# A change to a kernel

A Trainium2 kernel in Tile. Each change is traced through the code before it is run; then its result is given, and at the end why.

## The inputs

From the reference program:

~~~python
D_MODEL = 1024
BATCH = 1
SEQ = 512
DEPTH = 1
GRID_W = 64
CTX_LEN = 256
D_MIX = D_MODEL
D_POOL = D_MIX // 2
POOL_WINDOWS = (2, 4, 8, 16)
POOL_GW = D_POOL // len(POOL_WINDOWS)
D_ATTN = D_MIX - D_POOL
NA_HEADS = 8
NA_HEAD_DIM = D_ATTN // NA_HEADS
NA_KH_MAX = 8
NA_KW = 16
D_IN = D_POOL + 3 * D_ATTN
PEER_HEADS = 8
PEER_NKEYS = 128
PEER_N_EXPERTS = PEER_NKEYS * PEER_NKEYS
PEER_TOPK = 16
PEER_DKEY = 256
PEER_TOKEN_BLOCK = 128
N_MOD = 6
EPS = 1e-6
kernel_name = 'hybrid_pool_natten_peer_dit_layer'
_drawn_inputs = setup_inputs
def setup_inputs(seed: int = 0) -> dict:
    key = jax.random.key(seed)
    ks = jax.random.split(key, 18)
    f32 = jnp.float32
    D = D_MODEL
    def nrm(k, shape, s):
        return jax.random.normal(k, shape, f32) * s
    return {
        'x': nrm(ks[0], (BATCH, SEQ, D), 1.0),
        'c': nrm(ks[1], (BATCH, D), 1.0),
        'ctx': nrm(ks[2], (BATCH, CTX_LEN, D), 1.0),
        'c_ctx': nrm(ks[3], (D,), 1.0),
        'ada_w': nrm(ks[4], (DEPTH, D, N_MOD * D), 0.5 * D ** -0.5),
        'ada_b': nrm(ks[5], (DEPTH, N_MOD * D), 0.01),
        'norm1_g': 1.0 + nrm(ks[6], (DEPTH, D), 0.05),
        'w_in': nrm(ks[7], (DEPTH, D, D_IN), D ** -0.5),
        'pool_w': nrm(ks[8], (DEPTH, len(POOL_WINDOWS), POOL_GW, POOL_GW), POOL_GW ** -0.5),
        'pool_scale': 1.0 + nrm(ks[9], (DEPTH, D_POOL), 0.1),
        'na_rpb': nrm(ks[10], (DEPTH, NA_HEADS, 2 * NA_KH_MAX - 1, 2 * NA_KW - 1), 0.2),
        'w_out': nrm(ks[11], (DEPTH, D_MIX, D), D_MIX ** -0.5),
        'norm2_g': 1.0 + nrm(ks[12], (DEPTH, D), 0.05),
        'peer_wq': nrm(ks[13], (DEPTH, D, PEER_HEADS * PEER_DKEY), D ** -0.5),
        'peer_keys': nrm(ks[14], (DEPTH, PEER_HEADS, 2, PEER_NKEYS, PEER_DKEY // 2), (PEER_DKEY // 2) ** -0.5),
        'peer_u': nrm(ks[15], (DEPTH, PEER_N_EXPERTS, D), D ** -0.5),
        'peer_v': nrm(ks[16], (DEPTH, PEER_N_EXPERTS, D), 0.5),
        'final_g': 1.0 + nrm(ks[17], (D,), 0.05),
    }
def setup_inputs(seed=0):
    import zlib
    import numpy as np
    out = dict(_drawn_inputs(seed))
    spreads = {}
    factors = {'ctx': 2.667, 'ada_b': 4.277, 'norm1_g': 4.156, 'na_rpb': 8.0, 'norm2_g': 2.827}
    for name, (base, spread) in spreads.items():
        noise = np.random.default_rng([zlib.crc32(name.encode()), seed]).standard_normal(out[name].shape)
        drawn = base * np.exp(spread * noise) if base else spread * noise
        out[name] = jnp.asarray(drawn.astype(out[name].dtype))
    for name, factor in factors.items():
        out[name] = (out[name] * factor).astype(out[name].dtype)
    return out
~~~

## The kernel

This version passes the check below. Parts that the changes do not touch are left out, as marked.

~~~python
from contextlib import ExitStack
import concourse.bass as bass
import concourse.tile as tile
from concourse import mybir
F32 = mybir.dt.float32
F32R = mybir.dt.float32r
BF = mybir.dt.bfloat16
F16 = mybir.dt.float16
I32 = mybir.dt.int32
U32 = mybir.dt.uint32
AF = mybir.ActivationFunctionType
OP = mybir.AluOpType
AX = mybir.AxisListType
P = 128
D = 1024
KC = D // P
SEQ = 512
CTX = 256
H = 8
NK = 128
TOPK = 16
# ... lines 22 to 33 stand in the diff
GSCALE = 32768.0
WCH = 4
SIZES = [16 // (a + 1) for a in range(16)]
STARTS = [sum(SIZES[:a]) for a in range(16)]
NCAND = sum(SIZES)
WINDOWS = (2, 4, 8, 16)
def build(tc, A, out, taps=None):
    nc = tc.nc
    es = ExitStack()
    with es:
        _build(tc, nc, es, A, out, taps or {})
def _build(tc, nc, es, A, out, taps):
    PS = bass.MemoryType.PSUM
    persist = es.enter_context(tc.tile_pool(name="persist", bufs=1))
    stream = es.enter_context(tc.tile_pool(name="stream", bufs=1))
    dram = es.enter_context(tc.tile_pool(name="dram", bufs=1, space=bass.MemoryType.DRAM))
    ps1 = es.enter_context(tc.tile_pool(name="ps1", bufs=2, space=PS))
# ... lines 51 to 53 left out
    act = nc.scalar.activation
    def mm3(o, lh, ll, rh, rl, start, stop):
        nc.tensor.matmul(o, lh, rh, start=start, stop=False)
        nc.tensor.matmul(o, lh, rl, start=False, stop=False)
        nc.tensor.matmul(o, ll, rh, start=False, stop=stop)
    def split(x, hi, lo):
        act(hi, x, AF.Copy)
        nc.vector.tensor_sub(lo, x, hi.bitcast(F32))
    dma_engines = [nc.sync]
    def load_raw(src, eng=None):
# ... lines 64 to 73 stand in the diff
    nc.sync.dma_start(small, A["small"])
    g1T, g2T, psc, adab = small[:, 0:8], small[:, 8:16], small[:, 16:20], small[:, 20:68]
    edge, ccr, identf = small[:, 68:132], small[:, 132:148], small[:, 148:276]
    mhalf = persist.tile([P, 8], F32, name="mhalf")
    nc.vector.memset(mhalf, -0.5)
    xq = [persist.tile([P, D], F32, name=f"xq{t}") for t in range(4)]
    front = ExitStack()
    fp = front.enter_context(tc.tile_pool(name="front", bufs=1))
    psf = front.enter_context(tc.tile_pool(name="psf", bufs=2, space=PS))
    modT = fp.tile([P, 48, 2], F32, name="modT")
    cc = fp.tile([P, KC, 2], F32, name="cc")
    ccf = cc.rearrange("p k c -> p (k c)")
    et = fp.tile([P, 16], F32, name="et")
    act(et, ccr, AF.Exp, scale=-1.0)
# ... lines 88 to 90 left out
    ones = persist.tile([P, P], F32, name="ones")
    nc.vector.memset(ones, 1.0)
    def load_ada(c, kp):
        t = stream.tile([P, 2, D], F32, tag="raw", name="awr", bufs=3)
        nc.sync.dma_start(t, A["ada"][c, kp])
        return t
    def ada_dve(c, pool, tag, bufs):
        acc = pool.tile([P, D], F32, tag=tag, name="aacc", bufs=bufs)
        for kp in range(4):
            w = load_ada(c, kp)
            for j in range(2):
                k = 2 * kp + j
                if k == 0:
                    nc.vector.tensor_scalar(acc, w[:, j, :], cc[:, k, 0:1], None, op0=OP.mult)
                else:
                    nc.vector.scalar_tensor_tensor(acc, w[:, j, :], cc[:, k, 0:1], acc, op0=OP.mult, op1=OP.add)
        return acc
    def ada_col(c, acc):
        pt = ps1.tile([P, 512], F32, tag="p1", name="pcol")
        for k in range(KC):
            nc.tensor.matmul(pt[:, k:k + 1], acc[:, k * P:(k + 1) * P], ones[:, 0:1], start=True, stop=True)
        nc.vector.tensor_add(modT[:, 8 * c:8 * c + 8, 0], pt[:, 0:8], adab[:, 8 * c:8 * c + 8])
    def ada_row(c, acc, row, pool):
        for n in range(2):
            b = pool.tile([1, 512], F32, tag="pr" if pool is fp else "cand", name="brow", bufs=3 if pool is fp else 1)
            hs = slice(n * 512, (n + 1) * 512)
            nc.scalar.dma_start(b, A["ada_b"][c:c + 1, hs])
            nc.vector.tensor_add(acc[0:1, hs], acc[0:1, hs], b)
            pt = ps1.tile([P, 512], F32, tag="p1", name="prow")
            nc.tensor.matmul(pt, ones, acc[:, n * 512:(n + 1) * 512], start=True, stop=True)
            act(row[:, n * 512:(n + 1) * 512], pt, AF.Copy)
    ws = {}
    cxt = []
    def ld_x(t):
        nc.sync.dma_start(xq[t], A["x"][t * P:(t + 1) * P, :])
    def ld_c(t):
        c_ = fp.tile([P, D], F32, tag="cx", name="cx", bufs=2)
        nc.sync.dma_start(c_, A["ctx"][t * P:(t + 1) * P, :])
        cxt.append(c_)
    VNA = fp.tile([P, 6, 512], F32, name="vn")
    VN = [VNA[:, t, :] for t in range(6)]
    QZ = [fp.tile([P, 2, SEQ], F32, name=f"qz{j}") for j in range(4)]
    hhi = persist.tile([P, KC, SEQ], F32R, tag="hhi", name="hhi")
    hlo = persist.tile([P, KC, SEQ], F32R, tag="hlo", name="hlo")
# ... lines 135 to 140 left out
    for c, kp in ((0, 0), (1, 0), (0, 1), (1, 1), (0, 2), (0, 3), (1, 2)):
        if c == 0:
            ws[c, kp] = stream.tile([P, 2, D], F32, tag="wlo" if kp % 2 else "whi", name="aw0", bufs=2)
        else:
            ws[c, kp] = stream.tile([P, 2, D], F32, tag="raw", name="aw1", bufs=3)
        nc.sync.dma_start(ws[c, kp], A["ada"][c, kp])
    def rstd_of(x, pool):
        st = pool.tile([P, 2], F32, tag="st", name="st", bufs=4)
        scr = pool.tile([P, D], BF, tag="pool", name="sq", bufs=3)
        act(scr, x, AF.Square, accum_out=st[:, 0:1])
# ... lines 151 to 175 stand in the diff
        dg = fp.tile([P, 4, P], F32, tag="pr", name="dg", bufs=3)
        rs = [rstd_of(x, fp) for x in tiles]
        for t, r in enumerate(rs):
            nc.vector.tensor_scalar(dg[:, t, :], identf, r, None, op0=OP.mult)
        return dg
    def raw_T(tiles, dg, raw_of, runs, ks):
        for k in ks:
            pt = psf.tile([P, 512], F32, tag="TOS"[k % 3], name="pT")
            for t, x in enumerate(tiles):
                nc.tensor.matmul(pt[:, t * P:(t + 1) * P], x[:, k * P:(k + 1) * P], dg[:, t, :], start=True, stop=True)
            for dst, src in runs:
                if len(tiles) == 4:
                    act(dst(raw_of(k)), src(pt), AF.Copy)
                else:
                    nc.vector.tensor_copy(dst(raw_of(k)), src(pt))
    def modulate(raw_of, e, hi, lo):
        for k in range(KC):
            r = raw_of(k)
            act(r, r, AF.Identity, bias=modT[:, k, e:e + 1], scale=am1[:, k, e:e + 1])
            nc.vector.tensor_copy(hi[:, k, :], r)
            nc.vector.tensor_sub(lo[:, k, :], r, hi[:, k, :].bitcast(F32))
    craw = VNA[:, 0:4, :].rearrange("p a (b c) -> p (a b) c", c=CTX)
    c_of = lambda k: craw[:, k, :]
    x_of = lambda k: QZ[k // 2][:, k % 2, :]
    xruns = [(lambda t: t[:, 64:448], lambda p: p[:, 0:384]),
             (edges, lambda p: p[:, 384:512].rearrange("p (a c) -> p a c", c=64))]
    dgc = diag(cxt)
    raw_T(cxt, dgc, c_of, [(lambda t: t, lambda p: p[:, :CTX])], range(KC))
    dgx = diag(xq)
    acc0 = fp.tile([P, 2, D], F32, tag="m8", name="aacc2", bufs=2)
    pts = [ps1.tile([P, 512], F32, tag="p1", name="pada") for _ in range(2)]
    def ada0(kp, e):
        for j in range(2):
            k = 2 * kp + j
            if k == 0:
                nc.vector.tensor_scalar(acc0[:, e, :], ws[0, kp][:, j, :], cc[:, k, e:e + 1], None, op0=OP.mult)
            else:
                nc.vector.scalar_tensor_tensor(acc0[:, e, :], ws[0, kp][:, j, :], cc[:, k, e:e + 1], acc0[:, e, :],
                                               op0=OP.mult, op1=OP.add)
# ... lines 215 to 220 left out
    def mod_col(e):
        pt = psf.tile([P, 512], F32, tag="TO"[e], name="pcol2")
        for k in range(KC):
            nc.tensor.matmul(pt[:, k:k + 1], acc0[:, e, k * P:(k + 1) * P], ones[:, 0:1], start=True, stop=True)
        return lambda: nc.vector.tensor_add(modT[:, 0:8, e], pt[:, 0:8], adab[:, 0:8])
    raw_T(xq, dgx, x_of, xruns, range(0, 4))
# ... lines 227 to 229 left out
    w_raw = load_raw(A["w_in"][4])
    ws[1, 3] = fp.tile([P, 2, D], F32, tag="m8", name="aw1", bufs=2)
    for e in range(2):
        nc.sync.dma_start(ws[1, 3][:, e, :], A["ada"][1, 3][:, e, :])
    raw_T(xq, dgx, x_of, xruns, range(4, 6))
# ... lines 235 to 237 left out
    raw_T(xq, dgx, x_of, xruns, range(6, 8))
# ... lines 239 to 242 left out
    w_first = load_split(None, w_raw)
    ada1(3)
    mod_col(0)()
    rows = [fp.tile([2, 512], F32, tag="pr", name="arow", bufs=3) for _ in range(2)]
    pt = psf.tile([P, 512], F32, tag="O", name="pada2")
    act(rows[0], pts[0][0:2, :], AF.Copy)
    nc.vector.tensor_copy(rows[1], pts[1][0:2, :])
    for k in range(KC):
        nc.tensor.transpose(pt[:, 2 * k:2 * k + 2], rows[k // 4][:, (k % 4) * P:(k % 4 + 1) * P], identf[0:2, 0:2])
    nc.vector.tensor_add(modT[:, 8:16, :], pt[:, 0:16].rearrange("p (a c) -> p a c", c=2),
                         adab[:, 8:16][:, :, None].to_broadcast([P, 8, 2]))
    am1 = fp.tile([P, KC, 2], F32, name="am1")
    nc.vector.scalar_tensor_tensor(am1, modT[:, 8:16, :], 1.0, g1T[:, :, None].to_broadcast([P, KC, 2]),
                                   op0=OP.add, op1=OP.mult)
    mod1 = mod_col(1)
    chi = fp.tile([P, KC, CTX], F32R, tag="m8", name="chi", bufs=2)
    clo = fp.tile([P, KC, CTX], F32R, tag="m8", name="clo", bufs=2)
    modulate(x_of, 0, hhi, hlo)
    mod1()
    w_next = load_split(A["w_in"][5])
    modulate(c_of, 1, chi, clo)
    KT = [fp.tile([P, SEQ + CTX], F32, name=f"kT{j}") for j in range(4)]
    for j in range(4):
        nc.vector.memset(QZ[j][64:128, 0, :], 0.0)
        nc.vector.memset(QZ[j][0:64, 1, :], 0.0)
    xps = []
    g1row = persist.tile([P, D], F32, tag="row", name="g1row")
# ... lines 270 to 276 stand in the diff
            for n in range(2):
                hs = slice(n * 512, (n + 1) * 512)
                b = fp.tile([1, 512], F32, tag="pr", name="brow5", bufs=3)
                nc.sync.dma_start(b, A["ada_b"][5:6, hs])
                pt = ps1.tile([P, 512], F32, tag="p1", name="prow5")
                nc.tensor.matmul(pt[0:1, :], ones[:, 0:1], acc[:, hs], start=True, stop=True)
                nc.vector.tensor_add(b, b, pt[0:1, :])
                nc.sync.dma_start(g2_dram[:, hs], b)
        else:
            ada_col(c, acc)
# ... lines 287 to 340 stand in the diff
        nc.scalar.dma_start(pw, A["pool_w"][g])
        s = fp.tile([P, 528], F32, tag="pool", name="pl", bufs=3)
        nc.vector.tensor_add(s[:, 1:528], x[:, 0:527], x[:, 1:528])
        lo_, hi_ = 1, 528
        step = 1
        while step * 2 < w:
            s2 = fp.tile([P, 528], F32, tag="pool", name="pl", bufs=3)
            a, b = lo_ + step, hi_ - step
            nc.vector.tensor_add(s2[:, a:b], s[:, a - step:b - step], s[:, a + step:b + step])
            s, lo_, hi_, step = s2, a, b, step * 2
        hw = w // 2
        nc.vector.tensor_mul(s[:, 8:8 + hw], s[:, 8:8 + hw], edge[:, g * 16:g * 16 + hw])
        nc.vector.tensor_mul(s[:, 520 - hw:520], s[:, 520 - hw:520], edge[:, g * 16 + 8:g * 16 + 8 + hw])
        po = fp.tile([P, 512], F32, tag="pool", name="po", bufs=3)
        sv = s[:, 8:520].rearrange("p (r c) -> p c r", c=64)
        xv = x[:, 8:520].rearrange("p (r c) -> p c r", c=64)
        pv = po.rearrange("p (c r) -> p c r", r=8)
        for d0, s0, n in ((0, 8, 48), (48, 0, 8), (56, 56, 8)):
            nc.vector.scalar_tensor_tensor(pv[:, d0:d0 + n, :], sv[:, s0:s0 + n, :], 1.0 / w, xv[:, s0:s0 + n, :],
# ... lines 360 to 369 stand in the diff
    def ld_bias(n):
        if n < len(steps):
            b, h = steps[n]
            if b in (0, 3):
                nc.sync.dma_start(BIA[:, h, :], A["bias"][h, b // 3])
                act(BIA[:, h, :], BIA[:, h, :], AF.Copy, scale=-1.0)
    sums, ops = {}, {}
    def scores(b, h):
        kt, qs = KT[h // 2], QZ[h // 2][:, h % 2, b * P:(b + 1) * P]
        sp = psf.tile([P, 512], F32, tag="S", name="ps")
        if b < 3:
            nc.tensor.matmul(sp[:, 0:256], qs, kt[:, b * P:b * P + 256], start=True, stop=True)
            kb = [b, b + 1, 4, 5]
        else:
            nc.tensor.matmul(sp[:, 0:128], qs, kt[:, 0:P], start=True, stop=True)
            nc.tensor.matmul(sp[:, 128:256], qs, kt[:, 384:512], start=True, stop=True)
            kb = [0, 3, 4, 5]
        nc.tensor.matmul(sp[:, 256:512], qs, kt[:, SEQ:SEQ + CTX], start=True, stop=True)
        if h == 0:
            sums[b] = fp.tile([P, 2, H], F32, tag="sums", name="sums", bufs=2)
        pr = fp.tile([P, 512], F32, tag="pr", name="pr", bufs=3)
        st = fp.tile([P, 1], F32, tag="ast", name="ast", bufs=6)
        halves = lambda z: z.rearrange("p (a n) -> p a n", n=256)
        nc.vector.tensor_tensor_reduce(halves(pr), halves(sp), BIA[:, h::H - h, :], op0=OP.add, op1=OP.min,
# ... lines 394 to 399 stand in the diff
            nc.tensor.transpose(tp[:, j * P:(j + 1) * P], pr[:, j * P:(j + 1) * P], identf)
        pT = fp.tile([P, 528], F32, tag="pool", name="pT", bufs=3)[:, :512]
        act(pT, tp, AF.Copy)
        return b, h, pT, kb
    def values(b, h, pT, kb):
        if h == 0:
            ops[b] = psf.tile([P, 512], F32, tag="O", name="op")
        hs = slice(h * 64, (h + 1) * 64)
        for j in range(4):
            nc.tensor.matmul(ops[b][:, hs], pT[:, j * P:(j + 1) * P], VN[kb[j]][:, hs], start=j == 0, stop=j == 3)
    def normalise(b):
        nc.vector.reciprocal(sums[b][:, 1, :], sums[b][:, 0, :])
        ob = fp.tile([P, 528], F32, tag="xp", name="ob", bufs=4)[:, :512]
        heads = lambda z: z.rearrange("p (h d) -> p h d", d=64)
        nc.vector.tensor_mul(heads(ob), heads(ops[b]), sums[b][:, 1, :, None].to_broadcast([P, H, 64]))
        return ob
    def mix(b, ob):
        pt = ps1.tile([P, 512], F32, tag="p1", name="pmix")
        for j in range(4):
            nc.tensor.transpose(pt[:, j * P:(j + 1) * P], ob[:, j * P:(j + 1) * P], identf)
        dst = slice(b * P, (b + 1) * P)
        src = pt.rearrange("p (k q) -> p k q", q=P)
        act(mixh[:, 4:8, dst], src, AF.Copy)
        nc.vector.tensor_sub(mixl[:, 4:8, dst], src, mixh[:, 4:8, dst].bitcast(F32))
# ... lines 424 to 430 stand in the diff
        pt = ps1.tile([P, 512], F32, tag="p1", name="po")
        for k in range(KC):
            mm3(pt[:, :256], mixh[:, k, ts_], mixl[:, k, ts_],
                whi[:, k, :], wlo[:, k, :], k == 0, k == KC - 1)
# ... lines 435 to 452 stand in the diff
            q2.append(turn(*q1.pop(0)))
        if len(q2) > 1 or (n >= NS4 and q2):
            b, h, pT, kb = q2.pop(0)
            values(b, h, pT, kb)
            if h == H - 1:
                q3.append((b, n, normalise(b)))
        if q3 and (n > q3[0][1] or n >= NS4):
            b, _, ob = q3.pop(0)
            mix(b, ob)
# ... lines 462 to 469 stand in the diff
        tap(f"x1_{t}", xq[t])
    srcs = [A["wq"][n] for n in range(8)] + [A["u4"][n] for n in range(NK // 2)]
    raws, parts = {}, {}
    def ld(n):
        if n < len(srcs):
            raws[n] = load_raw(srcs[n])
    def sp_hi(n):
        if n < len(srcs):
            hi = stream.tile([P, KC, 256], F32R, tag="whi", name="whi", bufs=2)
            act(hi, raws[n], AF.Copy)
            parts[n] = [hi, None]
    def sp_lo(n):
        if n < len(srcs):
            lo = stream.tile([P, KC, 256], F32R, tag="wlo", name="wlo", bufs=2)
            nc.vector.tensor_sub(lo, raws.pop(n), parts[n][0].bitcast(F32))
            parts[n][1] = lo
    for n in range(3):
        ld(n)
    sp_hi(0)
    sp_lo(0)
# ... lines 490 to 501 stand in the diff
    ctx_manual = es.enter_context(tc.manual_schedule())
    w_dram = dram.tile([NTB, P, NK, TW], F32, name="w_dram")
    a_dram = dram.tile([NAHEAD // 2, P, 2, TD], F32, name="a_dram")
    def prod(n, half, cols):
        whi, wlo = parts[n]
        cs = slice(half * P, half * P + P)
        pt = ps1.tile([P, 512], F32, tag="p1", name="pa")
        for k in range(KC):
            mm3(pt[:, :cols], whi[:, k, cs], wlo[:, k, cs], hhi[:, k, :cols], hlo[:, k, :cols], k == 0, k == KC - 1)
        return pt
    route = ExitStack()
    kp = route.enter_context(tc.tile_pool(name="route", bufs=1))
    psk = route.enter_context(tc.tile_pool(name="psk", bufs=2, space=PS))
    rank = kp.tile([P, 32], F32, name="rank")
    nc.sync.dma_start(rank, A["rank"])
# ... lines 517 to 522 left out
    TBS = (3, 0, 1, 2)
# ... lines 524 to 526 left out
    def wq_unit(hp):
        if hp % 2 == 0:
            keyt[hp // 2] = qp.tile([P, 2, NK], F32, tag="keys", name="keys", bufs=4)
            nc.sync.dma_start(keyt[hp // 2], A["keys"][:, hp:hp + 2, :])
        pt = prod(hp // 2, hp % 2, SEQ)
        qts[hp] = qp.tile([P, SEQ], F32, tag="qT", name="pqT", bufs=8)
        act(qts[hp], pt, AF.Copy)
# ... lines 534 to 544 left out
    def topk_unit(q, t):
        sp = psk.tile([P, 512], F32, tag="S", name="psc")
        for j in range(4):
            hp = 4 * q + j
            nc.tensor.matmul(sp[:, j * P:(j + 1) * P], qts[hp][:, t * P:(t + 1) * P], keyt[hp // 2][:, hp % 2, :],
                             start=True, stop=True)
        sc = qp.tile([P, 4, NK], F32, tag="sc", name="sc", bufs=2)
        act(sc, sp.rearrange("p (a n) -> p a n", n=NK), AF.Copy)
        top16([(SV[t][:, 4 * q + j, :], SI[t][:, 4 * q + j, :], sc[:, j, :]) for j in range(4)])
    state = dict(ahead=0, pair=None)
    def ahead_unit():
        i = state["ahead"]
        if i >= NAHEAD:
            return
        state["ahead"] += 1
        n, e = divmod(i, 2)
        if e == 0:
            sp_lo(8 + n + 1)
            ld(8 + n + 4)
            state["pair"] = late.tile([P, 2, TD], F32, tag="a2", name="apair", bufs=2)
        pt = prod(8 + n, e, TD)
        act(state["pair"][:, e, :], pt[:, :TD], AF.Gelu)
        if e == 1:
            nc.scalar.dma_start(a_dram[n], state["pair"])
            if i < NAHEAD - 1:
                sp_hi(8 + n + 2)
    ld(3)
    sp_hi(1)
    for u in range(20):
        if u < 16:
            if u % 2 == 0:
                sp_lo(u // 2 + 1)
                ld(u // 2 + 4)
            wq_unit(u)
            if u % 2 == 1:
# ... lines 580 to 590 stand in the diff
    nc.gpsimd.iota(iota, pattern=[[2, NK // 2], [1, 2]], base=0, channel_multiplier=0,
                   allow_small_or_imprecise_dtypes=True)
    ED = persist.tile([P, P], I32, name="eD")
    GD = persist.tile([P, P], F32, name="gD")
    slots = {}
    post = []
    BUFS = {"cand": 1, "sib": 1, "dsi": 1, "jN": 1, "iN": 1, "posb": 1, "bN": 1}
    TAGS = {"geb": ("ohi", 1), "prd": ("G", 4)}
    def new_route(name, shape, dt):
        tag, bufs = TAGS.get(name, (name, BUFS.get(name, 2)))
        return wp_.tile(shape, dt, tag=tag, name=name, bufs=bufs)
    def decode(t, new):
        sv4 = SV[t].rearrange("p (h s) k -> p h s k", s=2)
        cand = new("cand", [P, H, NCAND], F32)
        for a in range(8):
            n = SIZES[a]
            nc.vector.tensor_add(cand[:, :, STARTS[a]:STARTS[a] + n],
                                 sv4[:, :, 0, a:a + 1].to_broadcast([P, H, n]), sv4[:, :, 1, 0:n])
        nc.vector.tensor_add(cand[:, :, STARTS[8]:], sv4[:, :, 0, 8:16],
                             sv4[:, :, 1, 0:1].to_broadcast([P, H, 8]))
        tv = new("tv", [P, H, 16], F32)
        pos = new("pos", [P, H, 16], U32)
        rows = [(tv[:, h, :], pos[:, h, :], cand[:, h, :]) for h in range(H)]
# ... lines 614 to 617 left out
        ge = new("ge", [P, H, 16], F32)
        gs = new("gs", [P, H], F32)
        nc.vector.tensor_sub(ge, tv, tv[:, :, 0:1].to_broadcast([P, H, 16]))
        act(ge, ge, AF.Exp)
        yield 0.3
        NS = H * 16
# ... lines 624 to 626 left out
        for s_ in range(2):
            nc.vector.tensor_copy(sib[:, s_].rearrange("p (k h) -> p k h", h=H), si4[:, s_])
        dsi = new("dsi", [P, 2, NS, 2], F16)
        nc.vector.tensor_copy(dsi[:, :, 0:H], sib[:, :, 0:H][:, :, :, None].to_broadcast([P, 2, H, 2]))
        nc.vector.tensor_sub(dsi[:, :, H:], sib[:, :, H:][:, :, :, None].to_broadcast([P, 2, NS - H, 2]),
                             sib[:, :, :NS - H][:, :, :, None].to_broadcast([P, 2, NS - H, 2]))
# ... lines 633 to 639 left out
        gebd, prdd = (z.rearrange("p r (h a x) -> p (r h) a x", h=H, x=2) for z in (geb, prd))
        def at_least(x, m):
            nc.vector.tensor_tensor(gebr, x.rearrange("p (a x) -> p a x", x=2)[:, None].to_broadcast(BR),
                                    rankp[:, m][:, :, None, :].to_broadcast(BR), op=OP.is_ge)
        def tree(dst):
            n = 8
            while n > 1:
                nc.vector.tensor_add(prd[:, 0:n], prd[:, 0:n], prd[:, n:2 * n])
                n //= 2
            nc.vector.tensor_add(dst, prd[:, 0], prd[:, 1])
# ... lines 650 to 653 left out
        nc.vector.tensor_reduce(gs, ge, AX.X, OP.add)
        nc.vector.reciprocal(gs, gs)
        gate = GD.rearrange("p (h k) -> p h k", k=16) if t == 3 else ge
        nc.vector.tensor_mul(gate, ge, gs[:, :, None].to_broadcast([P, H, 16]))
# ... lines 658 to 667 left out
        if t == 3:
            nc.vector.scalar_tensor_tensor(ED, iN, float(NK), jN, op0=OP.mult, op1=OP.add)
# ... lines 670 to 674 left out
        post.append([2, lambda: transposed(t, iN, jN, flat(gate), new)])
    def transposed(t, iN, jN, gate, new):
        tp = psk.tile([P, 512], F32, tag="S", name="ptr")
        for j, z in enumerate((iN, jN, gate)):
            nc.tensor.transpose(tp[:, j * P:(j + 1) * P], z, identf)
        PAIR = [P, P, 2]
        sl = kp.tile([P, 4, P, 2], F16, name=f"sl{t}")
        for m in range(2):
            act(sl[:, m], tp[:, m * P:(m + 1) * P][:, :, None].to_broadcast(PAIR), AF.Copy)
        gT = new("gT", [P, P], F32)
        act(gT, tp[:, 256:384], AF.Copy, scale=GSCALE)
        act(sl[:, 2], gT[:, :, None].to_broadcast(PAIR), AF.Copy)
        slots[t] = sl
        post.append([1, lambda: nc.vector.tensor_sub(sl[:, 3], gT[:, :, None].to_broadcast(PAIR), sl[:, 2])])
# ... lines 689 to 691 left out
    def wbatch_dve(t, tb):
        sl = slots[t]
        def bc(m):
            return sl[:, m, tb * TB:(tb + 1) * TB, :][:, :, None, :].to_broadcast(BSH)
        ohi = wp_.tile(BSH, F16, tag="ohi", name="ohi", bufs=1)
        ohj = wp_.tile(BSH, F16, tag="ohj", name="ohj", bufs=2)
        nc.vector.tensor_tensor(ohi, iotab, bc(0), op=OP.is_equal)
        nc.vector.tensor_tensor(ohj, iotab, bc(1), op=OP.is_equal)
        G = []
        for m in range(2):
            gm = wp_.tile(BSH, F16, tag="G", name="gm", bufs=4)
            nc.vector.tensor_mul(gm, ohi, bc(2 + m))
            G.append(gm)
        return t, tb, ohj, G
    def wbatch_pe(t, tb, ohj, G):
        w, b = divmod(tb * TB, TW)
# ... lines 708 to 711 left out
        for q in range(TB // 4):
# ... lines 713 to 718 left out
            act(stg[:, :, o0:o0 + 4], wp.rearrange("p t i -> p i t"), AF.Copy, scale=1.0 / GSCALE)
        if b + TB == TW:
            nc.scalar.dma_start(w_dram[t * (P // TW) + w], stg)
    def wphase():
        pend = None
        for t in (0, 1, 2):
            for tb in range(P // TB):
                nxt = wbatch_dve(t, tb)
                if pend is not None:
                    wbatch_pe(*pend)
                pend = nxt
# ... lines 730 to 739 stand in the diff
                z[0] -= 1
                if z[0] == 0:
                    post.remove(z)
                    z[1]()
    for t in (0, 1, 2):
        for cost in decode(t, new_route):
            pace(cost / UNIT_DVE)
    g2row = late.tile([P, D], F32, name="g2row")
    for _ in wphase():
        pace(UNIT_W)
    assert not post
    while state["ahead"] < NAHEAD:
        ahead_unit()
    route.close()
    mp = es.enter_context(tc.tile_pool(name="mainp", bufs=1))
    psa = es.enter_context(tc.tile_pool(name="psa", bufs=1, space=PS))
    acc = [[psa.tile([P, 512], F32, name=f"acc{t}_{c}") for c in range(2)] for t in range(TD // P)]
    accD = mp.tile([P, D], F32, name="accD")
    dots = persist.tile([P, P], F32, name="dots")
# ... lines 759 to 761 left out
    def g_issue(m):
        if m < len(gops):
            kind, s = gops[m]
            r = mp.tile([P, D], F32, tag="gr", name="gr", bufs=4)
            grows[m] = r
            nc.gpsimd.indirect_dma_start(out=r, out_offset=None, in_=A[kind],
                                         in_offset=bass.IndirectOffsetOnAxis(ap=ED[:, s:s + 1], axis=0))
    def g_use(m):
        kind, s = gops[m]
        r = grows.pop(m)
        if kind == "u":
            nc.vector.scalar_tensor_tensor(r, r, 1.0, h2D, op0=OP.mult, op1=OP.mult, accum_out=dots[:, s:s + 1])
            if s % 16 == 15:
                c = slice(s - 15, s + 1)
                act(wD[:, c], dots[:, c], AF.Gelu)
                nc.vector.tensor_mul(wD[:, c], wD[:, c], GD[:, c])
        else:
            nc.vector.scalar_tensor_tensor(accD, r, wD[:, s:s + 1], accD, op0=OP.mult, op1=OP.add)
    na, nf = NAHEAD // WCH, (NK - NAHEAD) // WCH
    order = [na, na + 1]
    ia = 0
    for f in range(2, nf):
        while ia < na and ia * (nf - 1) < (f - 1) * na:
            order.append(ia)
            ia += 1
        order.append(na + f)
# ... lines 788 to 791 left out
    for x in range(-1, NK):
        if x + 3 < NK and seq[x + 3] >= NAHEAD and seq[x + 3] % 2 == 0:
            loads.append(("u", seq[x + 3] // 2))
        if 0 <= x + 1 < NK and seq[x + 1] % 2 == 1:
            loads.append(("v", seq[x + 1] // 2))
# ... lines 797 to 799 left out
    for k, l in enumerate(loads):
# ... lines 801 to 804 left out
    def issue(k):
# ... lines 806 to 810 left out
        if ring[k] == 0:
            r = stream.tile([P, KC * 256], F32, tag="raw", name="raw", bufs=3)
# ... lines 813 to 817 left out
        else:
            r = r.rearrange("p (a d) -> p a d", d=D)
            nc.sync.dma_start(r, A["v"][2 * n * P:(2 * n + 2) * P, :].rearrange("(a p) d -> p a d", p=P))
# ... lines 821 to 826 left out
    alist = [i // 2 for i in seq if i < NAHEAD and i % 2 == 0]
    aidx = [0]
    def load_a():
        if aidx[0] < len(alist):
            n = alist[aidx[0]]
            aidx[0] += 1
            ap_ = late.tile([P, 2, TD], F32, tag="a2", name="apair2", bufs=2)
# ... lines 834 to 842 left out
    def m_u(x):
        if x < NK and seq[x] >= NAHEAD and seq[x] % 2 == 0:
            n = seq[x] // 2
            if parts[8 + n][1] is None:
                sp_lo(8 + n)
                consumed("u", n)
    def m_uh(x):
        if x < NK and seq[x] >= NAHEAD and seq[x] % 2 == 0 and 8 + seq[x] // 2 not in parts:
            sp_hi(8 + seq[x] // 2)
    def m_a(x):
        if x < NK and seq[x] >= NAHEAD:
# ... lines 854 to 857 left out
    def m_vh(x):
        if x < NK:
            vh = mp.tile([P, D], F32R, tag="vh", name="vh", bufs=3)
            act(vh, vrs[seq[x]], AF.Copy)
            vs[seq[x]] = [vh, None]
    def m_vl(x):
        if x < NK:
            i = seq[x]
            vl = mp.tile([P, D], F32R, tag="vl", name="vl", bufs=3)
# ... lines 867 to 870 left out
    def m_wa(x):
        if x < NK:
# ... lines 873 to 876 left out
            act(wah, avals[i], AF.Copy)
            was[i] = [wah, None]
    def m_wl(x):
        if x < NK:
# ... lines 881 to 884 left out
            if i < NAHEAD and i % 2 == 1:
                load_a()
    def m_c(x, tbs, cols=(0, 1)):
        wah, wal = was[seq[x]]
        vh, vl = vs[seq[x]]
        for t in tbs:
            ts_ = slice(t * P, (t + 1) * P)
            for c in cols:
                cs = slice(c * 512, (c + 1) * 512)
# ... lines 894 to 896 left out
    def fin_g():
        nc.sync.dma_start(g2row, bass.AP(tensor=g2_dram.tensor, offset=g2_dram.offset, ap=[[0, P], [1, D]]))
        fgrow.append(stream.tile([P, KC * 256], F32, tag="raw", name="fgrow", bufs=3)[:, :D])
        nc.sync.dma_start(fgrow[0], bass.AP(tensor=A["fg"].tensor, offset=A["fg"].offset, ap=[[0, P], [1, D]]))
    def fin_y(t, c):
        if c == 0:
            fin[t] = (mp.tile([P, D], F32, tag="gr", name="y", bufs=4), mp.tile([P, 4], F32, tag="fst", name="fst", bufs=4))
        y, st = fin[t]
        cs = slice(c * 512, (c + 1) * 512)
        nc.vector.tensor_mul(y[:, cs], accD[:, cs] if t == 3 else acc[t][c], g2row[:, cs])
        nc.vector.tensor_add(y[:, cs], y[:, cs], xq[t][:, cs])
        scr = mp.tile([P, 512], F32, tag="wt", name="sq", bufs=2)
        act(scr, y[:, cs], AF.Square, accum_out=st[:, c:c + 1])
    def fin_z(t, c):
        y, st = fin[t]
        cs = slice(c * 512, (c + 1) * 512)
# ... lines 913 to 915 left out
    def fin_o(t):
        y, st = fin[t]
        nc.vector.scalar_tensor_tensor(st[:, 2:3], st[:, 1:2], 1.0 / D, st[:, 2:3], op0=OP.mult, op1=OP.add)
        nc.gpsimd.tensor_tensor(st[:, 3:4], st[:, 2:3], mhalf[:, 0:1], op=OP.pow)
        for c in range(2):
            cs = slice(c * 512, (c + 1) * 512)
# ... lines 922 to 955 left out
    for _ in range(2):
# ... lines 957 to 1017 left out
def _layout(inp):
# ... lines 1019 to 1030 left out
    bias = np.full((H, 2, P, 256), NEG, f)
# ... lines 1032 to 1076 left out
def make(arrays, taps=()):
    import concourse.bacc as _bacc
    nc = _bacc.Bacc("TRN2", target_bir_lowering=False, num_devices=1)
    A = {k: nc.dram_tensor("in_" + k, v.shape, mybir.dt.from_np(v.dtype), kind="ExternalInput").ap()
         for k, v in arrays.items()}
    out = nc.dram_tensor("out_0", (SEQ, D), F32, kind="ExternalOutput").ap()
    T = {k: nc.dram_tensor(k, s, dt, kind="ExternalOutput").ap() for k, s, dt in taps}
# ... lines 1084 to 1096 left out
~~~

## The check

Each version is built for the chip and then run in the instruction-level simulator with its race detector on. The run must end, and the outputs must be finite and agree with the reference within bounds. A version can fail by a data race, a semaphore race, a deadlock, NaN or inf, wrong values, a read of memory that it has not written, or a refusal by the build. The simulator fills memory that was never written with NaN and refuses most reads of bytes that still belong to an earlier tile. Tile gives a tile its slot at its first write; tiles of one tag take their slots in the order in which the code first writes them, while other ready work may be reordered; a deadlock over slots is found when the kernel is built. The race detector takes semaphore waits and drains, with what follows from them, as order. Queue order serves between TensorE's matmuls and transposes, except in the row-tile case below; on another engine it does not order a compute instruction's write after an earlier compute instruction's read, whatever the distance. It also counts as data races, when nothing orders them, two engines on one PSUM bank and 32-partition quadrant, reads included; two matmuls from different row tiles of one tiling mode into one bank and quadrant; and two Pool instructions in which different Q7 cores both read or both write the same 16 partitions, the cores being counted from each operand's start partition. A wait on an engine's compute instruction covers its earlier compute instructions. Most reads of SBUF or PSUM bytes last written under another tensor's name are refused, padding included.

## Change 1, to the kernel above

~~~diff
--- before.py
+++ after.py
@@ -22,12 +22,12 @@
 EPS = 1e-6
 NEG = -1e30
 TD = 384
-NAHEAD = 52
-UNIT_DVE = 3.02
-UNIT_W = 1.02
+NAHEAD = 56
+UNIT_DVE = 2.85
+UNIT_W = 1.05
+HOLD = 2
 GF, GA = 2, 1
 GX = 5
-N5 = 17
 TW = 32
 NTB = TD // TW
 TB = 16
@@ -64,10 +64,10 @@
         t = stream.tile([P, KC, 256], F32, tag="raw", name="raw", bufs=3)
         (eng or nc.sync).dma_start(t, src)
         return t
-    def load_split(src, t=None):
+    def load_split(src, t=None, pool=None):
         t = t or load_raw(src)
-        hi = stream.tile([P, KC, 256], F32R, tag="whi", name="whi", bufs=2)
-        lo = stream.tile([P, KC, 256], F32R, tag="wlo", name="wlo", bufs=2)
+        hi = (pool or stream).tile([P, KC, 256], F32R, tag="m8" if pool else "whi", name="whi", bufs=2)
+        lo = (pool or stream).tile([P, KC, 256], F32R, tag="m8" if pool else "wlo", name="wlo", bufs=2)
         split(t, hi, lo)
         return hi, lo
     small = persist.tile([P, 276], F32, name="small")
@@ -151,25 +151,6 @@
         nc.vector.tensor_scalar(st[:, 1:2], st[:, 0:1], 1.0 / D, EPS, op0=OP.mult, op1=OP.add)
         nc.gpsimd.tensor_tensor(st[:, 0:1], st[:, 1:2], mhalf[:, 0:1], op=OP.pow)
         return st[:, 0:1]
-    def norm_T(tiles, a_of, b_of, hi, lo, runs, pool, pst, keep=None):
-        n = len(tiles)
-        dg = pool.tile([P, 4, P], F32, tag="pr", name="dg", bufs=3)
-        for t, x in enumerate(tiles):
-            r = rstd_of(x, pool)
-            nc.vector.tensor_scalar(dg[:, t, :], identf, r, None, op0=OP.mult)
-        for k in range(KC):
-            pt = pst.tile([P, 512], F32, tag="T", name="pT")
-            for t in range(n):
-                nc.tensor.matmul(pt[:, t * P:(t + 1) * P], tiles[t][:, k * P:(k + 1) * P], dg[:, t, :],
-                                 start=True, stop=True)
-            tmp = pool.tile([P, 512], F32, tag="pr", name="htmp", bufs=3)
-            for dst, src in runs:
-                act(dst(tmp), src(pt), AF.Identity, bias=b_of(k), scale=a_of(k))
-            w = n * P
-            nc.vector.tensor_copy(hi[:, k, :w], tmp[:, :w])
-            nc.vector.tensor_sub(lo[:, k, :w], tmp[:, :w], hi[:, k, :w].bitcast(F32))
-            if keep is not None:
-                keep(k, tmp)
     def edges(t):
         return t.rearrange("p (a c) -> p a c", c=64)[:, ::7, :]
     def diag(tiles):
@@ -270,7 +251,7 @@
     a2 = persist.tile([P, KC], F32, name="a2")
     g2_dram = dram.tile([1, D], F32, name="g2_dram")
     def ada_more(c):
-        acc = ada_dve(c, fp, "m8", 2)
+        acc = ada_dve(c, fp, "cx", 2)
         if c == 2:
             ada_row(2, acc, g1row, fp)
         elif c == 5:
@@ -287,54 +268,12 @@
         if c == 4:
             nc.vector.tensor_scalar_add(a2, modT[:, 32:40, 0], 1.0)
             nc.vector.tensor_mul(a2, a2, g2T)
+    ADA_AT = {6: 2, 7: 3, 1: 4, 3: 5}
     def order_kj(g):
         if g == 4:
             return [(k, j) for k in range(KC) for j in range(2)]
         return [(k, j) for j in range(2) for k in range(KC)]
-    for g in (4, 5, 6, 7, 2, 3, 0, 1):
-        whi, wlo = {4: w_first, 5: w_next}.get(g) or load_split(A["w_in"][g])
-        if g in (3, 0, 1):
-            ada_more({3: 2, 0: 3, 1: 4}[g])
-        sec, half = divmod(g, 2)
-        if sec == 3:
-            for t in range(6):
-                pt = psf.tile([P, 512], F32, tag="S", name="pz")
-                sh, sl = (hhi, hlo) if t < 4 else (chi, clo)
-                c0 = (t if t < 4 else t - 4) * P
-                for k in range(KC):
-                    mm3(pt[:, :256], sh[:, k, c0:c0 + P], sl[:, k, c0:c0 + P], whi[:, k, :], wlo[:, k, :],
-                        k == 0, k == KC - 1)
-                act(VN[t][:, half * 256:half * 256 + 256], pt[:, :256], AF.Copy)
-            continue
-        pzs = [psf.tile([P, 512], F32, tag="S", name="pz") for _ in range(2)]
-        for k, j in order_kj(g):
-            cs = slice(j * P, (j + 1) * P)
-            mm3(pzs[j], whi[:, k, cs], wlo[:, k, cs], hhi[:, k, :], hlo[:, k, :], k == 0, k == KC - 1)
-        if g == 4:
-            start.close()
-        for j in range(2):
-            jj = half * 2 + j
-            cs = slice(j * P, (j + 1) * P)
-            pt = pzs[j]
-            if sec == 2:
-                act(KT[jj][:, :SEQ], pt, AF.Copy)
-                pc = psf.tile([P, 512], F32, tag="O", name="pz2")
-                for k in range(KC):
-                    mm3(pc[:, :CTX], whi[:, k, cs], wlo[:, k, cs], chi[:, k, :], clo[:, k, :], k == 0, k == KC - 1)
-                act(KT[jj][:, SEQ:], pc[:, :CTX], AF.Copy)
-            elif sec == 1:
-                for e in range(2):
-                    r = slice(e * 64, e * 64 + 64)
-                    act(QZ[jj][r, e, 0:384], pt[r, 64:448], AF.Copy, scale=-0.125)
-                    act(QZ[jj][r, e, 384:512].rearrange("p (a c) -> p a c", c=64), edges(pt[r, :]), AF.Copy, scale=-0.125)
-            else:
-                xp = fp.tile([P, 528], F32, tag="xp", name="xp", bufs=4)
-                nc.vector.memset(xp[:, 0:8], 0.0)
-                nc.vector.memset(xp[:, 520:528], 0.0)
-                act(xp[:, 8:520].rearrange("p (r c) -> p r c", c=64), pt.rearrange("p (c r) -> p r c", r=8), AF.Copy)
-                xps.append(xp)
-    mixh = persist.tile([P, KC, SEQ], F32R, tag="hhi", name="mixh")
-    mixl = persist.tile([P, KC, SEQ], F32R, tag="hlo", name="mixl")
+    pooled = []
     def pooling(g, x):
         w = WINDOWS[g]
         pw = fp.tile([P, P], F32, tag="pw", name="pw", bufs=2)
@@ -360,10 +299,9 @@
                                            op0=OP.mult, op1=OP.subtract)
         pt = ps1.tile([P, 512], F32, tag="p1", name="pp")
         nc.tensor.matmul(pt, pw, po, start=True, stop=True)
-        ps_ = fp.tile([P, 512], F32, tag="pool", name="psd", bufs=3)
-        act(ps_, pt, AF.Copy, scale=psc[:, g:g + 1])
-        nc.vector.tensor_copy(mixh[:, g, :], ps_)
-        nc.vector.tensor_sub(mixl[:, g, :], ps_, mixh[:, g, :].bitcast(F32))
+        if not pooled:
+            pooled.append(fp.tile([P, 4, 512], F32, tag="m8", name="psd", bufs=2))
+        act(pooled[0][:, g, :], pt, AF.Copy, scale=psc[:, g:g + 1])
     BIA = fp.tile([P, H + 1, 256], F32, name="bias")
     nc.vector.memset(BIA[:, H, :], 0.0)
     steps = [(b, h) for b in range(4) for h in range(H)]
@@ -394,6 +332,61 @@
                                        scale=1.0, scalar=3.0e38, accum_out=st)
         act(pr, pr, AF.Exp, bias=st, scale=-1.0, accum_out=sums[b][:, 0, h:h + 1])
         return b, h, pr, kb
+    q1 = []
+    def early_scores():
+        for n in range(H):
+            ld_bias(n)
+        for n in range(2):
+            q1.append(scores(*steps[n]))
+    for g in (4, 5, 6, 7, 0, 1, 2, 3):
+        whi, wlo = {4: w_first, 5: w_next}.get(g) or load_split(A["w_in"][g])
+        if g in ADA_AT:
+            ada_more(ADA_AT[g])
+        sec, half = divmod(g, 2)
+        if sec == 3:
+            for t in range(6):
+                pt = psf.tile([P, 512], F32, tag="S", name="pz")
+                sh, sl = (hhi, hlo) if t < 4 else (chi, clo)
+                c0 = (t if t < 4 else t - 4) * P
+                for k in range(KC):
+                    mm3(pt[:, :256], sh[:, k, c0:c0 + P], sl[:, k, c0:c0 + P], whi[:, k, :], wlo[:, k, :],
+                        k == 0, k == KC - 1)
+                act(VN[t][:, half * 256:half * 256 + 256], pt[:, :256], AF.Copy)
+            continue
+        pzs = [psf.tile([P, 512], F32, tag="T" if g == 3 and j else "S", name="pz") for j in range(2)]
+        for k, j in order_kj(g):
+            cs = slice(j * P, (j + 1) * P)
+            if g == 3 and j == 1 and k == 0:
+                early_scores()
+            mm3(pzs[j], whi[:, k, cs], wlo[:, k, cs], hhi[:, k, :], hlo[:, k, :], k == 0, k == KC - 1)
+        if g == 4:
+            start.close()
+        for j in range(2):
+            jj = half * 2 + j
+            cs = slice(j * P, (j + 1) * P)
+            pt = pzs[j]
+            if sec == 2:
+                act(KT[jj][:, :SEQ], pt, AF.Copy)
+                pc = psf.tile([P, 512], F32, tag="O", name="pz2")
+                for k in range(KC):
+                    mm3(pc[:, :CTX], whi[:, k, cs], wlo[:, k, cs], chi[:, k, :], clo[:, k, :], k == 0, k == KC - 1)
+                act(KT[jj][:, SEQ:], pc[:, :CTX], AF.Copy)
+            elif sec == 1:
+                for e in range(2):
+                    r = slice(e * 64, e * 64 + 64)
+                    act(QZ[jj][r, e, 0:384], pt[r, 64:448], AF.Copy, scale=-0.125)
+                    act(QZ[jj][r, e, 384:512].rearrange("p (a c) -> p a c", c=64), edges(pt[r, :]), AF.Copy, scale=-0.125)
+            else:
+                xp = fp.tile([P, 528], F32, tag="xp", name="xp", bufs=4)
+                nc.vector.memset(xp[:, 0:8], 0.0)
+                nc.vector.memset(xp[:, 520:528], 0.0)
+                act(xp[:, 8:520].rearrange("p (r c) -> p r c", c=64), pt.rearrange("p (c r) -> p r c", r=8), AF.Copy)
+                xps.append(xp)
+                pooling(jj, xp)
+    mixh = persist.tile([P, KC, SEQ], F32R, tag="hhi", name="mixh")
+    mixl = persist.tile([P, KC, SEQ], F32R, tag="hlo", name="mixl")
+    act(mixh[:, 0:4, :], pooled[0], AF.Copy)
+    nc.vector.tensor_sub(mixl[:, 0:4, :], pooled[0], mixh[:, 0:4, :].bitcast(F32))
     def turn(b, h, pr, kb):
         tp = psf.tile([P, 512], F32, tag="T", name="tp")
         for j in range(4):
@@ -424,7 +417,7 @@
     wout = {}
     def out_unit(g, t):
         if g not in wout:
-            wout[g] = load_split(A["w_out"][g])
+            wout[g] = load_split(A["w_out"][g], pool=fp if g == 2 else None)
         whi, wlo = wout[g]
         cs = slice(g * 256, (g + 1) * 256)
         ts_ = slice(t * P, (t + 1) * P)
@@ -435,18 +428,13 @@
         tmp = fp.tile([P, 256], F32, tag="otmp", name="otmp", bufs=1)
         nc.vector.tensor_mul(tmp, pt[:, :256], g1row[:, cs])
         nc.vector.tensor_add(xq[t][:, cs], xq[t][:, cs], tmp)
-    for n in range(H):
-        ld_bias(n)
-    q1, q2, q3 = [], [], []
-    units = {20: (0, 0), 23: (0, 1), 26: (1, 0), 29: (1, 1), 31: (0, 2), 33: (1, 2)}
+    q2, q3 = [], []
+    units = {15: (0, 0), 19: (1, 0), 22: (0, 1), 25: (2, 0), 28: (1, 1), 31: (0, 2), 33: (2, 1), 34: (1, 2), 35: (2, 2)}
     NS4 = len(steps)
     for n in range(NS4 + 5):
-        if n in (2, 6, 10, 14):
-            pooling((n - 2) // 4, xps[(n - 2) // 4])
-        if n == N5:
-            ada_more(5)
         if n < NS4:
-            q1.append(scores(*steps[n]))
+            if n >= 2:
+                q1.append(scores(*steps[n]))
             if n >= 2 * H:
                 ld_bias(n + H)
         if len(q1) > 2 or (n >= NS4 and q1):
@@ -462,8 +450,8 @@
         if n in units:
             out_unit(*units[n])
     assert not (q1 or q2 or q3)
-    for g in range(4):
-        for t in range(4):
+    for t in range(4):
+        for g in range(4):
             if (g, t) not in units.values():
                 out_unit(g, t)
     for t in range(4):
@@ -490,12 +478,41 @@
     hhi = persist.tile([P, KC, SEQ], F32R, tag="hhi", name="h2hi")
     hlo = persist.tile([P, KC, SEQ], F32R, tag="hlo", name="h2lo")
     h2D = persist.tile([P, D], F32, tag="row", name="h2D")
-    def keepD(k, tmp):
-        pt = psf.tile([P, 512], F32, tag="O", name="pD")
+    dg2 = fp.tile([P, 4, P], F32, tag="pr", name="dg2", bufs=3)
+    def scale2(t):
+        st = fp.tile([P, 4], F32, tag="st2", name="st2", bufs=4)
+        scr = fp.tile([P, D], BF, tag="pool", name="sq2", bufs=3)
+        act(scr[:, :768], xq[t][:, :768], AF.Square, accum_out=st[:, 0:1])
+        act(scr[:, 768:], xq[t][:, 768:], AF.Square, accum_out=st[:, 1:2])
+        nc.vector.tensor_scalar(st[:, 2:3], st[:, 0:1], 1.0 / D, EPS, op0=OP.mult, op1=OP.add)
+        nc.vector.scalar_tensor_tensor(st[:, 2:3], st[:, 1:2], 1.0 / D, st[:, 2:3], op0=OP.mult, op1=OP.add)
+        nc.gpsimd.tensor_tensor(st[:, 3:4], st[:, 2:3], mhalf[:, 0:1], op=OP.pow)
+        nc.vector.tensor_scalar(dg2[:, t, :], identf, st[:, 3:4], None, op0=OP.mult)
+    def turn2(k, ts):
+        for t in ts:
+            nc.tensor.matmul(pts2[k][:, t * P:(t + 1) * P], xq[t][:, k * P:(k + 1) * P], dg2[:, t, :],
+                             start=True, stop=True)
+    def ready2(k):
+        tmp = fp.tile([P, 512], F32, tag="pr", name="htmp", bufs=3)
+        act(tmp, pts2[k], AF.Identity, bias=modT[:, 24 + k, 0:1], scale=a2[:, k:k + 1])
+        nc.vector.tensor_copy(hhi[:, k, :], tmp)
+        nc.vector.tensor_sub(hlo[:, k, :], tmp, hhi[:, k, :].bitcast(F32))
+        pt = ps1.tile([P, 512], F32, tag="p1", name="pD")
         nc.tensor.transpose(pt[:, 0:P], tmp[:, 384:512], identf)
         act(h2D[:, k * P:(k + 1) * P], pt[:, 0:P], AF.Copy)
-    norm_T(xq, lambda k: a2[:, k:k + 1], lambda k: modT[:, 24 + k, 0:1], hhi, hlo,
-           [(lambda t: t, lambda p: p)], fp, psf, keepD)
+    for t in range(4):
+        scale2(t)
+    pts2 = {}
+    for k in range(6):
+        pts2[k] = psf.tile([P, 512], F32, tag="TSO"[k % 3], name="pT")
+        turn2(k, (0, 1, 2))
+    for k in range(KC):
+        if k < 6:
+            turn2(k, (3,))
+        else:
+            pts2[k] = psf.tile([P, 512], F32, tag="TSO"[k % 3], name="pT")
+            turn2(k, range(4))
+        ready2(k)
     tap("h2D", h2D)
     front.close()
     late = es.enter_context(tc.tile_pool(name="late", bufs=1))
@@ -580,11 +597,11 @@
                 sp_hi(u // 2 + 2)
         else:
             ahead_unit()
+        if u >= 4:
+            topk_unit((u - 4) // 4, TBS[(u - 4) % 4])
         if u == 19:
             ahead_unit()
             ahead_unit()
-        if u >= 4:
-            topk_unit((u - 4) // 4, TBS[(u - 4) % 4])
     score.close()
     wp_ = route.enter_context(tc.tile_pool(name="wbuild", bufs=1))
     iota = wp_.tile([P, NK // 2, 2], F16, name="iota")
@@ -730,10 +747,10 @@
                 yield
         wbatch_pe(*pend)
         yield
-    credit = [0.4]
+    credit = [0.0]
     def pace(units):
         credit[0] += units
-        while credit[0] >= 1 and state["ahead"] < NAHEAD:
+        while credit[0] >= 1 and state["ahead"] < NAHEAD - HOLD:
             credit[0] -= 1
             ahead_unit()
             for z in post[:]:
~~~

### Trace

1. Hunks in order.
- Constants: NAHEAD 56 (`a_dram` 28 pairs), UNIT_DVE, UNIT_W, new HOLD=2, N5 removed.
- `load_split` takes `pool`; with it hi and lo go to tag "m8" (bufs 2) instead of "whi"/"wlo".
- `norm_T` removed.
- `ada_more`: `acc` moves from "m8" to "cx".
- Projection loop removed here; `ADA_AT`, `pooled` added.
- `pooling` writes `pooled[0]` [P,4,512], tag "m8".
- Projection loop re-added, order 4,5,6,7,0,1,2,3; `early_scores` inside g=3; `pzs[1]` of g=3 on PSUM tag "T"; `mixh`/`mixl` chunks 0:4 filled from `pooled[0]`.
- `out_unit`: `wout[2]` in "m8".
- New `units`; scores 0 and 1 skipped in the loop.
- Tail loop becomes t outer, g inner; touches "whi", "wlo", "p1", "otmp".
- Second norm rewritten: `dg2` and `tmp` ("pr"), "st2", eight `pts2` on T/S/O, `pD` on "p1".
- `topk_unit` moved before two `ahead_unit` calls.
- `credit` 0.0; `pace` stops at 54.

2. Tag "cx". Both slots first hold the ctx tiles, last read by `raw_T(cxt, ...)`. The four `acc` tiles (g=6, 7, 1, 3) are [P,D] fp32, the same 4 KiB. Each is consumed inside its own `ada_more`, so two slots suffice. `g1row` is written at g=6, `modT[:, 24:32]` at g=7 and `a2` at g=1, all ahead of their readers.

3. Tag "m8". First writes in order: `acc0`, `ws[1,3]`, `chi`, `clo`, `psd`, `wout[2]` hi, lo. `chi`/`clo` are last read by the t=4,5 matmuls of g=7. `psd` is first written in g=0, which follows. Does `wout[2]` find two slots? `psd` is last read by `tensor_sub(mixl[:, 0:4, :], pooled[0], ...)`, before the attention loop, and `wout[2]` is split at n=25. Both slots are free by then. Each tile is 8 KiB per partition. Pooling jj=0..3 fills all four planes of `psd`.

4. `early_scores` at g=3, j=1, k=0. `scores(0,0)` and `scores(0,1)` read `QZ[0]` (written in g=2, plus the memsets), `KT[0]` (g=4) and `BIA` planes 0, 1 and 8, loaded just before or memset. Tag "S" has two slots: `pzs[0]` holds one until its copies, which come later in the code. The first `sp` takes the other and is released by its `tensor_tensor_reduce`, which needs nothing later. The second `sp` can take that slot, or the one of `pzs[0]`, whose copies depend only on the finished j=0 matmuls. `pzs[1]` sits on "T" and asks nothing of "S". Two `pr` tiles hold two of three "pr" slots until `turn`; the `brow5` tiles precede them. No cycle forms here.

5. `mixh`/`mixl` reuse "hhi"/"hlo" (one slot each). Their first writes wait for the last g=3 matmul, which depends on nothing written after them. Closed.

6. Attention loop by hand. `q1` starts at 2, so n=0,1 do nothing; n=2 appends step 2 and turns step 0. `values` of step i runs at n=i+3. Block 0 ends at n=10 and mixes at 11; block 1 mixes at 19; block 2 at 27; block 3 ends and mixes at n=34. Units with t=0 run at 15, 19, 25; t=1 at 22, 28, 33; t=2 at 31, 34, 35. Every unit follows the mix of its block.

7. Slots of "whi"/"wlo" (bufs 2). `wout[0]` is split at n=15 and `wout[1]` at n=19, which takes both slots of each tag. `wout[2]` lives in "m8". `units` covers g=0,1,2 for t=0,1,2. The new tail, `for t in range(4): for g in range(4)`, emits in order (3,0), (3,1), (3,2), (0,3), (1,3), (2,3), (3,3).

8. Can (3,0) get its weights? `wout[3] = load_split(A["w_out"][3], pool=None)` makes `hi` on "whi" and `lo` on "wlo". The write `act(hi, x, AF.Copy)` needs a free "whi" slot. The holders `wout[0]` and `wout[1]` are last read by `mm3(pt[:, :256], mixh..., whi[:, k, :], wlo[:, k, :], ...)` in (0,3) and (1,3), both later in the code.

9. Could reordering run (0,3) first? Each unit allocates `pt = ps1.tile([P, 512], F32, tag="p1", name="po")`. Tiles of one tag are first written in code order, so the `po` of (0,3) cannot be written before the `po` of (3,0). The first write of that tile is `matmul(o, lh, rh, start=...)` with `rh` the `hi` of `wout[3]`. The chain: `po`(3,0) needs `wout[3]` hi, which needs the release of `wout[0]` or `wout[1]`, which needs the matmuls of (0,3) or (1,3), which need `po`(3,0) written first. The tag "otmp" orders only the units' `tensor_mul` writes the same way, not their matmuls. In the old g-major order (0,3) and (1,3) were emitted before any third weight pair. The moved `wout[2]` relieves only g=2; g=3 still asks for a third slot of a two-slot tag. The cycle holds on every schedule.

10. Second norm, briefly. `scale2` sums columns 0:768 and 768:1024 into `st[:, 0:1]` and `st[:, 1:2]` and combines both with 1/D and EPS; the Pool `pow` has SBUF operands only. `pts2[0..5]` take T,S,O,T,S,O, six slots of `psf`, all earlier holders finished. `turn2(k, (3,))` uses `start=True` on columns 384:512; the Trainium skill, "PSUM — Partial Sum Buffer", states that this clears the written-bits of the bank but leaves data, and nothing accumulates afterwards. k=6 ("T") follows `ready2(0)`, k=7 ("S") follows `ready2(1)`. "pr" carries `dg2` plus two rotating `tmp`. Bias `modT[:, 24 + k, 0:1]` and scale `a2` match the removed call.

11. Pacing. Six units are done before `decode`; `wphase` yields 3×8+1 = 25 times, 26.25 units at 1.05. `post` entries count down only inside the `pace` loop, which now stops at 54. The `decode` costs are mostly left out, so whether `assert not post` holds cannot be computed. The entries need only three units after each append, and 48 units remain. The final `while` finishes 54 and 55. The `topk_unit` move at u=19 touches only its own "S" and "sc" tiles.

12. Weighing. Steps 2 to 6 and 10 close, and step 11 shows no fault on the printed lines. Steps 7 to 9 give a slot cycle between "whi"/"wlo" and "p1" in the t-major tail, independent of timing. Such a cycle is found when the kernel is built, so it is met before any data fault could show. The forecast is a deadlock at `out_unit(3, 0)`.

Verdict before the run: it deadlocks (chance of passing: 6 in 100).

### Result

The version deadlocked.

~~~text
DeadlockException: Deadlock detected!
Tile whi_2307 (needed by I-2309, InstActivation from kernel.py::60) is waiting for a slot of tag 'whi' (without tag= or offset=, a tile's tag is its name) of pool 'stream' (bufs=2); all of that tag's slots are held by whi_1665, whi_1791.
Tile raw_2511 (needed by I-2512, InstDMACopy from kernel.py::65) is waiting for a slot of tag 'raw' (without tag= or offset=, a tile's tag is its name) of pool 'stream' (bufs=3); all of that tag's slots are held by raw_2305, raw_2507, raw_2509.
If the tiles on a line above must be live at the same time, raise bufs= for their tag or give some of them another tag.
  line 1108, in kernel: nc = make(arrays)
  line 1101, in make: with tile.TileContext(nc) as tc:
~~~

## Trying a fix

Steps 7 to 9 found it: `whi_2307` is the high half of `wout[3]`, and `whi_1665` and `whi_1791` are those of `wout[0]` and `wout[1]`. The `raw_2511` line follows from it. Placing (0, 3) at free step 36 releases a pair and keeps the t-major tail.

~~~diff
--- before.py
+++ after.py
@@ -430,5 +430,5 @@
         nc.vector.tensor_add(xq[t][:, cs], xq[t][:, cs], tmp)
     q2, q3 = [], []
-    units = {15: (0, 0), 19: (1, 0), 22: (0, 1), 25: (2, 0), 28: (1, 1), 31: (0, 2), 33: (2, 1), 34: (1, 2), 35: (2, 2)}
+    units = {15: (0, 0), 19: (1, 0), 22: (0, 1), 25: (2, 0), 28: (1, 1), 31: (0, 2), 33: (2, 1), 34: (1, 2), 35: (2, 2), 36: (0, 3)}
     NS4 = len(steps)
     for n in range(NS4 + 5):
~~~

Block 3 mixes at n=34 and the loop reaches n=36, so (0, 3) finds its inputs and is the last reader of `wout[0]`. Its `po` precedes that of (3, 0), so `wout[3]` gets a slot of "whi" and "wlo", and its raw tile is released. No tile is added. The remaining risk is a second fault in the rewritten norm or the pacing, whose costs are partly left out. Chance of passing: 84 in 100.

The patched version passed the check.

The run confirms that the one-line edit cures the fault for the check; the patched version was not run on a chip. It emits one unit earlier and gives up only the place of (0, 3) after the three (3, t) units. The tail itself is another place to mend: a g-major loop would also release `wout[0]` first. The rewritten norm and the pacing passed with it, but no run tested either alone.

## Why change 1 failed

A slot is freed after its tile's last use, and tiles of one tag are first written in code order; the check states the second rule. Each unit first writes a `po` tile of tag "p1", so the units start in code order. A third weight pair on "whi" and "wlo" therefore finds a slot only if the last unit of an earlier pair has been emitted before the unit that needs it. Before the change, the g-major tail emitted the units that end the first two pairs ahead of any unit of group 3.

On a chip. The build stops while the instructions are being ordered, so no program exists and nothing reaches a chip.

The trace in hindsight. The forecast was right, and steps 7 to 9 decided it. The trace did not follow the chain on to tag "raw", which the second line of the message shows. Step 4's claim that "S" forms no cycle in `early_scores` holds: the patched version leaves those lines unchanged and passed. Step 11 could not compute the pacing because the `decode` costs are left out; the patched version keeps the same pacing and passed, so `assert not post` holds. The last sentence of step 11 is too narrow: `topk_unit` also reads `qts` and `keyt` and hands slices of `SV` and `SI` to `top16`. The verdict does not rest on it. The runs showed no second fault.

To carry over. When a loop nest over weight groups and token tiles is swapped, list the emitted order and count how many weight tiles of one tag are live at once against `bufs`. A holder's last use must be able to run before the first write that needs its slot, given the order that other shared tags impose.
